# A change to a kernel

A Trainium2 kernel in raw Bass. Each change is traced through the code before it is run; then its result is given, and at the end why.

## The inputs

From the reference program:

~~~python
D_MODEL = 1024
BATCH = 1
SEQ = 256
DEPTH = 2
GRID_W = 64
CTX_LEN = 256
N_MIXERS = 3
N_LAYERS_A = (DEPTH + 2) // N_MIXERS
N_LAYERS_B = (DEPTH + 1) // N_MIXERS
N_LAYERS_C = DEPTH // N_MIXERS
N_MOD = 6
HEAD_DIM = 64
N_HEADS = D_MODEL // (2 * HEAD_DIM)
V_HEAD_DIM = 2 * HEAD_DIM
Q_BLOCK = 128
ROPE_THETA = 10000.0
D_FF = 4 * D_MODEL
HYENA_EMB_DIM = 33
HYENA_FILTER_ORDER = 64
HYENA_SHORT_WIDTH = 3
HYENA_DECAY_TARGET = 1e-2
HYENA_FAST_DECAY_PCT = 0.3
HYENA_SLOW_DECAY_PCT = 1.5
CONV_WIDTH = 31
NORM_EPS = 1e-6
LN_EPS = 1e-5
DEPTH_2 = 1
MIX = D_MODEL // 2
GM_CHUNK = 128
GM_GROUPS = 4
GM_GW = MIX // GM_GROUPS
CONV_WIDTH_2 = 4
LRU_BLOCKS = 8
LRU_BW = MIX // LRU_BLOCKS
LRU_C = 8.0
N_HEADS_2 = 8
HEAD_DIM_2 = MIX // N_HEADS_2
N_KV = 2
HPG = N_HEADS_2 // N_KV
CMP_LEN = 32
CMP_STRIDE = 16
SLC_LEN = 64
SLC_TOPN = 8
WIN = 512
NSA_Q = N_HEADS_2 * HEAD_DIM_2
NSA_KV = N_KV * HEAD_DIM_2
POOL_WINDOWS = (2, 4, 8, 16)
POOL_GROUPS = len(POOL_WINDOWS)
EPS = 1e-6
def setup_inputs(seed=0):
    out = dict(first_inputs(seed))
    for name, value in second_inputs(seed + 1).items():
        if name != "x":
            out[name + "_2"] = value
    return out
def setup_inputs(seed=0):
    import zlib
    import numpy as np
    out = dict(_drawn_inputs(seed))
    spreads = {}
    factors = {'hy_b_short': 2.827,
     'hy_b_out': 29.431,
     'gm_norm_g_2': 32.541,
     'gm_b_2': 27.744,
     'lru_ba_2': 64.0,
     'lru_bx_2': 51.35,
     'cmp_pe_2': 59.614,
     'pool_scale_2': 22.033,
     'router_b_group_2': 56.104,
     'router_b_expert_2': 42.949,
     'final_norm_g_2': 8.366,
     'attn_subln': 3.244,
     'hy_b_in': 4.776,
     'conv_b_2': 6.045,
     'lru_wa_2': 3.603,
     'norm2_g_2': 8.0}
    for name, (base, spread) in spreads.items():
        noise = np.random.default_rng([zlib.crc32(name.encode()), seed]).standard_normal(out[name].shape)
        drawn = base * np.exp(spread * noise) if base else spread * noise
        out[name] = jnp.asarray(drawn.astype(out[name].dtype))
    for name, factor in factors.items():
        out[name] = (out[name] * factor).astype(out[name].dtype)
    return out
~~~

## The kernel

This version passes the check below. Parts that the changes do not touch are left out, as marked.

~~~python
from contextlib import ExitStack
import math
import numpy as np
import concourse.bass as bass
from concourse import mybir
F32 = mybir.dt.float32
F32R = mybir.dt.float32r
ACT = mybir.ActivationFunctionType
ALU = mybir.AluOpType
AX = mybir.AxisListType.X
P = 128
D = 1024
KT = D // P
T = 256
TT = T // P
DFF = 4096
HEADS = 8
RING = 3
CW = 2048
EXPERTS = 16
DENSE = 4
# ... lines 22 to 69 left out
    after = {w: 1 for w in range(12)}
# ... lines 71 to 78 left out
        for _ in range(after.get(w, 0)):
# ... lines 80 to 84 left out
STREAM, AT, MODS = weight_stream()
N_CHUNKS = len(STREAM)
I_QKV, I_AO, I_MLP0, I_HY, I_HO, I_MLP1, I_PROJ, I_BR, I_WO, I_MOE = (AT[w] for w in (0, 12, 16, 48, 60, 64, 96, 112, 136, 140))
# ... lines 88 to 130 left out
def shape_constants():
# ... lines 132 to 141 left out
    first = (p % 32) < 16
# ... lines 143 to 185 left out
def program(nc, A, out):
    n_chunks = N_CHUNKS
    stack = ExitStack()
    sems = {}
    def s(name):
        if name not in sems:
            sems[name] = stack.enter_context(nc.semaphore(name))
        return sems[name]
# ... lines 194 to 204 left out
    def cuts(tag, step):
        n = dict(turns_of[step])[tag]
        return [(c, slice(KT // n * c, KT // n * (c + 1))) for c in range(n)]
    def nth(tag, step, count):
        before = 0
        for t, n in turns_of[step]:
            if t == tag:
                return s(step), before + count
            before += n
        raise KeyError((tag, step))
# ... lines 215 to 239 left out
    def routed(eng, step, n=None):
# ... lines 241 to 258 left out
    with stack:
        def alloc(where, name, shape, dt=F32):
            return where.enter_context(nc.sbuf_tensor(name, [P, *shape], dt))
        raw = alloc(stack, "raw", [RING, CW])
        macc = alloc(stack, "macc", [RING, 256])
        whi = alloc(stack, "whi", [RING, CW], F32R)
        wlo = alloc(stack, "wlo", [RING, CW], F32R)
        h = alloc(stack, "h", [KT, T])
        uhi = alloc(stack, "uhi", [KT, T], F32R)
        ulo = alloc(stack, "ulo", [KT, T], F32R)
        y = alloc(stack, "y", [KT, T])
        with ExitStack() as st:
            sq = alloc(st, "sq", [KT, T])
        slot_out = alloc(stack, "slot_out", [2, D], F32R)
        std = alloc(stack, "std", [T])
        rstd = alloc(stack, "rstd", [T])
        par = alloc(stack, "par", [NPAR])
        con = alloc(stack, "con", [NCONST])
        modv = alloc(stack, "modv", [96, 2])
        coef = alloc(stack, "coef", [10, KT])
        small = alloc(stack, "small", [64])
# ... lines 280 to 285 stand in the diff
            kbuf = alloc(st, "kbuf", [HEADS, 2 * T])
            vbuf = alloc(st, "vbuf", [4, D])
            with ExitStack() as st2:
# ... lines 289 to 338 left out
        with ExitStack() as st:
# ... lines 340 to 345 left out
            wrhi = alloc(st, "wrhi", [KT, 20], F32R)
            wrlo = alloc(st, "wrlo", [KT, 20], F32R)
# ... lines 348 to 359 left out
            first_chunk = st.enter_context(nc.sbuf_tensor("first_chunk", [P, EXPERTS], mybir.dt.int32))
            ranked = alloc(st, "ranked", [4, EXPERTS])
            weigh2 = alloc(st, "weigh2", [TT, ROUTED, 2], F32R)
# ... lines 363 to 369 stand in the diff
            xlo = alloc(st, "xlo", [KT, T], F32R)
        def pcol(name, a=0, k=None):
            c0, n = PCOL[name]
            return par[:, c0 + a:c0 + (a + k if k else n)]
# ... lines 374 to 377 left out
        def over_tiles(x, n):
            return x.unsqueeze(1).to_broadcast([P, n, x.shape[1]])
        def over_cols(x, w):
            return x.unsqueeze(2).to_broadcast([P, x.shape[1], w])
        def f32(x):
            return x.bitcast(F32)
        def mod_scale(layer, part, who):
            return modv[:, layer * 48 + part * 8:layer * 48 + part * 8 + 8, who]
# ... lines 386 to 402 left out
        pair_x = ((xhi, xlo), (uhi, ulo))
# ... lines 404 to 413 left out
        cmp_t = sq[0:NCMP].rearrange("p a c -> p (a c)").rearrange("p (u q) -> p u q", u=16)
        cmp_p = sq[:, 0, 0:2 * HEADS * NCMP].rearrange("p (t h n) -> p t h n", t=TT, h=HEADS)
        nsa_e = mixb[:, 0:4, :].rearrange("p (a b) k -> p a b k", a=2)
        nsa_t = mixb[:, 4:8, :]
# ... lines 418 to 424 stand in the diff
        @block.sync
        def _(sp):
            W = A["weights"]
# ... lines 428 to 449 left out
            for x in range(1, EXPERTS):
                chunk = sp.value_load(first_chunk[0:1, x - 1:x], min_val=I_MOE, max_val=expert_at(EXPERTS - 1))
# ... lines 452 to 458 left out
            for c, part in cuts("final", "normed"):
                sp.wait_ge(*nth("final", "normed", c + 1))
                sp.dma_start(out[:, part, :], y[:, part, :]).then_inc(s("stored"), 16)
            sp.wait_ge(s("stored"), 16 * len(cuts("final", "normed")))
        @block.gpsimd
        def _(pool):
            pool.wait_ge(s("chunk_used"), I_HY)
# ... lines 466 to 480 left out
            pool.wait_ge(s("chunk_used"), I_MOE)
# ... lines 482 to 485 left out
        def _(pe):
            mm = nc.tensor.matmul
            def three(o, w0, w1, x0, x1, first, last, **kw):
                mm(o, w0, x0, start=first, stop=False, **kw)
                mm(o, w1, x0, start=False, stop=False, **kw)
                return mm(o, w0, x1, start=False, stop=last, **kw)
            def three_rows(mm, o, a0, a1, w0, w1, first, last):
                mm(o, a0, w0, start=first, stop=False)
                mm(o, a0, w1, start=False, stop=False)
                return mm(o, a1, w0, start=False, stop=last)
            def idle_work(bank, n):
                for _ in range(n):
                    mm(ps[:, bank, 0:T], ones, ccol("cos"), start=True, stop=True)
            def weights_ready(i, n=None, step=0):
                pe.wait_ge(s("lo_ready"), up(i + 1, n, step))
            def used(ins):
                ins.then_inc(s("chunk_used"), 1)
            def tiles(i, bank_of, xs, kts=8, width=2, cols=T, k0=0, first=True, last=True, x_wait=None, between=None):
                sl = i % RING
                span = P * width
                for m in range(width):
                    for x_i, (x0, x1) in enumerate(xs):
                        o = bank_of(m, x_i)
                        for k in range(kts):
                            if callable(x_wait):
                                if m == 0:
                                    x_wait(k)
                            elif x_wait and m == 0:
                                tag = x_wait[x_i] if len(xs) > 1 else x_wait
                                for c, part in cuts(tag, "lo"):
                                    if part.start == k:
                                        pe.wait_ge(*nth(tag, "lo", c + 1))
                            w = k * span + m * P
                            ins = three(o, whi[:, sl, w:w + P], wlo[:, sl, w:w + P], x0[:, k0 + k, :], x1[:, k0 + k, :],
                                        first and k == 0, last and k == kts - 1)
# ... lines 521 to 526 stand in the diff
                for x0, x1 in xs:
                    for t0 in range(TT):
                        o = out_of(tt)
                        tt += 1
                        for k in range(KT):
                            w0, w1 = (w[:, sl, k * 256:k * 256 + ncols] for w in (whi, wlo))
                            a0, a1 = (x[:, k, t0 * P:(t0 + 1) * P] for x in (x0, x1))
                            mm(o, a0, w0, start=k == 0, stop=False)
                            mm(o, a0, w1, start=False, stop=False)
                            ins = mm(o, a1, w0, start=False, stop=k == KT - 1)
                return ins
            def modulation(i, q, n=None, step=0, turn=0):
# ... lines 539 to 542 left out
                used(ins)
            def sum_part(tag, bank, c, src=sq):
                _, part = cuts(tag, "squares")[c]
                pe.wait_ge(*nth(tag, "squares", c + 1))
                for k in range(part.start, part.stop):
                    ins = mm(ps[:, bank, 0:T], ones, src[:, k, :], start=k == 0, stop=k == KT - 1)
                if part.stop == KT:
                    ins.then_inc(s("sumsq"), 1)
            def sum_squares(tag, bank, src=sq):
                for c, _ in cuts(tag, "squares"):
                    sum_part(tag, bank, c, src)
# ... lines 554 to 599 left out
            def sum_quarters(tag, bank):
# ... lines 601 to 603 left out
                pe.wait_ge(*nth(tag, "squares", 4))
# ... lines 605 to 614 left out
            for i, g, q in items(I_QKV, I_ATT):
# ... lines 616 to 622 left out
                if g < 4:
                    ins = tiles(i, lambda m, x_i: ps[:, b + m, (1 - x_i) * T:(2 - x_i) * T], [lat, con_x],
                                x_wait=("x", "ctx") if g == 0 else None)
# ... lines 626 to 663 left out
            def spread_head_roots():
                pe.wait_ge(s("o_copied"), HEADS)
                pe.wait_ge(s("mod_drained"), mods_before(I_AO) + 1)
                pe.wait_ge(s("o_rstd"), 1)
                for hd in range(HEADS):
                    ins = mm(ps[:, 4 + hd // 2, (hd % 2) * T:(hd % 2 + 1) * T], ident[0:HEADS, hd:hd + 1].to_broadcast([HEADS, P]),
# ... lines 670 to 682 left out
                if u % 2 == 0 and u < 2 * HEADS:
                    modulation(I_ATT + u // 2, MODS.index(I_ATT + u // 2))
            sum_head_squares(6)
# ... lines 686 to 705 stand in the diff
                        if g is None:
                            modulation(i, q, n, len(body), len(body) - slots)
# ... lines 708 to 714 stand in the diff
                    used(tiles(i0 + len(body) * turns + r, lambda m, _: ps[:, r, m * T:(m + 1) * T], [(uhi, ulo)]))
                pe.wait_ge(*mlp_nth(tag, "free", 16 + slots))
                idle_work(6, 5)
                for i, g, q in items(*out_span(layer)):
# ... lines 719 to 727 left out
                    used(tiles(i, lambda m, _: ps[:, 2 * (m0 % 2) + m, 0:T], [(hid_hi, hid_lo)], k0=8 * kg,
                               first=kg == 0, last=kg == 3))
                sum_quarters(tag, 4)
                idle_work(6, 10)
            mlp(0, "mlp0", I_MLP0)
            def turn_v(j):
# ... lines 734 to 738 left out
                for m in range(2):
                    for t0 in range(TT):
                        ins = nc.tensor.transpose(ps[:, 2 + j % 2, (2 * m + t0) * P:(2 * m + t0 + 1) * P],
# ... lines 742 to 753 stand in the diff
                    filter_taps(0, g - 1)
                if g in (4, 5):
                    filter_spec(0, g - 4)
# ... lines 757 to 760 left out
                    turn_v(g - 6)
                if g in (8, 9):
                    filter_spec(1, g - 8)
# ... lines 764 to 772 stand in the diff
                ins.then_inc(s("vspec"), 1)
            for half in range(2):
                pe.wait_ge(s("yspec_ready"), half + 1)
                for m in range(4):
# ... lines 777 to 783 stand in the diff
            def compress():
                pe.wait_ge(s("blocks_ready"), 1)
                pe.wait_ge(s("cmp_loaded"), 16 * 2)
                for c in range(2):
                    for l in range(CMP_LEN):
                        for g in range(2):
                            a = slice(g * HD, (g + 1) * HD)
# ... lines 791 to 793 left out
            def compress_out():
                pe.wait_ge(s("cmp_gelu"), 1)
                for g in range(2):
                    a = slice(g * HD, (g + 1) * HD)
# ... lines 798 to 802 left out
            def nsa_scores(u):
                j, g, qt = head(u)
                a = slice(g * HD, (g + 1) * HD)
# ... lines 806 to 821 left out
            def nsa_values(u):
# ... lines 823 to 827 left out
                for b in range(2):
                    for k in range(qt + 1):
                        n = b * (qt + 1) + k
                        mm(o, vsw[:, k, b * P + g * HD:b * P + (g + 1) * HD], nsa_t[:, 2 * (u % 2) + n // 2, (n % 2) * P:(n % 2 + 1) * P],
# ... lines 832 to 838 stand in the diff
                    pe.wait_ge(s("proj_drained"), g - 3)
                weights_ready(i)
                if g in (4, 12, 13):
                    ins = by_token(i, lambda tt: ps[:, g % 4, tt * 256:tt * 256 + 256], [u_parts])
# ... lines 843 to 849 stand in the diff
                if g == 4:
                    compress_out()
            def beside(t):
# ... lines 853 to 874 left out
                if t == 6:
                    pe.wait_ge(s("gm_ready"), 1)
                    pe.wait_ge(s("rec_tanh"), 2)
                    for qt in range(2):
                        for g in range(2):
                            a = slice(g * HD, (g + 1) * HD)
# ... lines 881 to 897 left out
            for t in range(24):
# ... lines 899 to 913 left out
                if g < 4:
                    used(tiles(i, lambda m, _: ps[:, 6 + g % 2, m * T:(m + 1) * T], [u_parts], between=mid))
                else:
                    used(tiles(i, lambda m, _: ps[:, 6 + m // 2, (m % 2) * T:(m % 2 + 1) * T], [(yhi, ylo)], kts=MT, width=4, k0=MT * n,
                               between=mid))
                if t in END:
                    attend(END[t])
                beside(t)
            pe.wait_ge(s("nsa_out_hi"), 4)
# ... lines 923 to 938 stand in the diff
                i = expert_at(x) + c
                weights_ready(i)
                used(tiles(i, lambda m, _: ps[:, c, m * T:(m + 1) * T], [u_parts]))
            def dense_down(x, j):
# ... lines 943 to 946 left out
                sl = i % RING
                for m, half in ((0, 0), (2, 0), (0, 1), (1, 0), (1, 1), (2, 1), (3, 0), (3, 1)):
                    pe.wait_ge(s("moe_hid"), 2 * x + half + 1)
                    o = ps[:, 4 + 2 * j + m // 2, (m % 2) * T:(m % 2 + 1) * T]
                    for k in (2 * half, 2 * half + 1):
                        w = k * 512 + m * P
                        ins = three(o, whi[:, sl, w:w + P], wlo[:, sl, w:w + P], ehi[:, k, :], elo[:, k, :], k == 0, k == 3)
                used(ins)
# ... lines 955 to 968 left out
            def spread_row(o, one):
                mm(o, one.to_broadcast([EXPERTS, P]), cbt[0:EXPERTS, 0, :], start=True, stop=False)
                return mm(o, one.to_broadcast([EXPERTS, P]), cbt[0:EXPERTS, 1, :], start=False, stop=True)
# ... lines 972 to 1062 left out
            def slot_rows(r, c):
                i, bank = expert_at(DENSE + r) + c, c // 2
                weights_ready(i)
                sl = i % RING
                o = ps[:, bank, (c % 2) * 256:(c % 2 + 1) * 256]
                x0, x1 = (x[:, :, (r % 2) * P:(r % 2 + 1) * P] for x in pair_x[r // 2 % 2])
# ... lines 1069 to 1088 left out
            def slot_down(r, j):
# ... lines 1090 to 1092 left out
                sl = i % RING
# ... lines 1094 to 1127 left out
        def _(act):
            fn = nc.scalar.activation
            def split(i, n=None, step=0):
                if i >= n_chunks and n is None or i in MODS:
                    return
                sl = i % RING
                if n is None:
                    act.wait_ge(s(f"raw_loaded{raw_slot(i)}"), 16 * raw_loads(i))
                else:
                    act.wait_ge(s(f"raw_loaded{sl}"), up(16 * (i // RING + 1), n, 16 * step // RING))
                if i >= RING:
                    act.wait_ge(s("chunk_used"), up(i - RING + 1, n, step))
                fn(whi[:, sl, :], raw_at(i) if n is None else raw[:, sl, :], ACT.Copy).then_inc(s("hi_ready"), 1)
# ... lines 1141 to 1143 left out
            eps = ccol("eps")
            def squares(tag, src, dst=sq):
                for c, part in cuts(tag, "squares"):
                    fn(dst[:, part, :], src[:, part, :], ACT.Square).then_inc(s("squares"), 1)
            def root_ahead():
                fn(small[:, 60:61], eps, ACT.Sqrt)
            def root(tag, bank):
                act.wait_ge(*nth(tag, "sumsq", 1))
                fn(std[:], ps[:, bank, 0:T], ACT.Sqrt, bias=eps, scale=1.0 / D).then_inc(s("std"), 1)
            def high(tag, src, dst, shift=None):
                for c, part in cuts(tag, "hi"):
                    act.wait_ge(*nth(tag, "normed", c + 1))
                    if shift is None:
                        ins = fn(dst[:, part, :], src[:, part, :], ACT.Copy)
                    else:
                        for k in range(part.start, part.stop):
                            ins = fn(dst[:, k, :], src[:, k, :], ACT.Identity, bias=shift[:, k:k + 1])
                    ins.then_inc(s("hi"), 1)
            def next_squares(tag, prev, dst=sq):
                for c, part in cuts(tag, "squares"):
                    act.wait_ge(*nth(prev, "h", c + 1))
# ... lines 1165 to 1170 stand in the diff
            root("x", 4)
            act.wait_ge(s("ctx_loaded"), 16)
            squares("ctx", ctx, y)
            split(0)
            high("x", y, uhi, mod_scale(0, 0, 0))
            root("ctx", 5)
# ... lines 1177 to 1182 left out
            act.wait_ge(*nth("x", "lo", 4))
# ... lines 1184 to 1186 left out
            for i, g, q in items(I_QKV, I_ATT):
# ... lines 1188 to 1192 left out
                if g < 4:
                    ins = fn(kbuf[:, 2 * g:2 * g + 2, :], ps[:, b:b + 2, :], ACT.Copy)
                elif g < 8:
                    ins = fn(qbuf[:, 2 * (g - 4):2 * (g - 4) + 2, :], ps[:, b, :].rearrange("p (m t) -> p m t", m=2), ACT.Copy)
                else:
                    v0 = (g - 8) * 256
                    ins = fn(vbuf[:, :, v0:v0 + 256], ps[:, b:b + 2, :].rearrange("p b (t c) -> p (b t) c", t=2), ACT.Copy)
# ... lines 1200 to 1203 left out
            def exps(u):
# ... lines 1205 to 1207 left out
                for p in range(2):
                    ins = fn(ebuf[:, u % 2, p, :], ps[:, 2 * (u % 2) + p, :], ACT.Exp, scale=SCALE,
# ... lines 1210 to 1212 left out
            def head_roots():
                act.wait_ge(s("o_sumsq"), 1)
                fn(std[0:HEADS, :], ps[0:HEADS, 0, 0:T], ACT.Sqrt, bias=eps[0:HEADS, :], scale=1.0 / P).then_inc(s("o_std"), 1)
            fn(small[:, 24:26], small[:, 22:24], ACT.Exp).then_inc(s("lam_exps"), 1)
            for u in range(2 * HEADS + 4):
                if u < 2 * HEADS:
                    exps(u)
                if 2 <= u <= 2 * HEADS + 1:
# ... lines 1221 to 1224 left out
                    fn(atb[:, (v // 2) % 2, :, (v % 2) * P:(v % 2 + 1) * P], ps[:, 4 + v % 2, :].rearrange("p (k q) -> p k q", k=4),
                       ACT.Copy).then_inc(s("att_copied"), 1)
                if u % 2 == 0 and u < 2 * HEADS:
                    split(I_ATT + u // 2 + RING)
                if u >= 5 and u % 2:
# ... lines 1230 to 1232 left out
                    fn(obuf[:, hd, :], ps[:, 6, 0:T], ACT.Copy).then_inc(s("o_copied"), 1)
            root_ahead()
            head_roots()
            for c in range(4):
                act.wait_ge(s("o_normed"), c + 1)
                fn(uhi[:, 2 * c:2 * c + 2, :], obuf[:, 2 * c:2 * c + 2, :], ACT.Copy).then_inc(s("o_hi"), 1)
# ... lines 1239 to 1260 left out
            def relu_squared(tag, g, c, n=None, step=0):
# ... lines 1262 to 1267 left out
                fn(dst, r2, ACT.Copy).then_inc(s("mlp_hid_hi"), 1)
# ... lines 1269 to 1304 left out
            def store_spec(half, kind):
                act.wait_ge(s("filter_spec"), 2 * half + kind + 1)
                fn(spec[:, 2 * kind:2 * kind + 2, half * 512:half * 512 + 512],
                   ps[:, SPEC_BANK[half, kind]:SPEC_BANK[half, kind] + 2, :], ACT.Copy).then_inc(s("spec_stored"), 1)
            def turned(j):
                act.wait_ge(s("v_turned"), j + 1)
                fn(vtok[:, :, 2 * j * P:(2 * j + 2) * P].rearrange("p t (m c) -> p m t c", m=2),
                   ps[:, 2 + j % 2, :].rearrange("p (m t c) -> p m t c", m=2, t=TT), ACT.Copy).then_inc(s("vtok_stored"), 1)
# ... lines 1313 to 1315 left out
            act.wait_ge(*nth("hy_in", "lo", 4))
            act.dma_start(y[:].rearrange("p a c -> p (a c)"), A["decay"].rearrange("p t c -> p (t c)")).then_inc(s("decay_loaded"), 16)
            for g in range(12):
# ... lines 1319 to 1323 left out
                first = (16, 8, 0)[g // 4] + 2 * (g % 4)
                for m in range(2):
                    ins = fn(zpad[:, g % 2, m, 1:T + 1], ps[:, g % 2, m * T:(m + 1) * T], ACT.Identity, bias=pcol("hy_b_in", first + m, 1))
                ins.then_inc(s("hy_drained"), 1)
# ... lines 1328 to 1335 left out
            for half in range(2):
                a = slice(4 * half, 4 * half + 4)
                act.wait_ge(*nth("hy", "normed", half + 1))
                fn(uhi[:, a, :], hv[:, a, :], ACT.Copy).then_inc(s("hi"), 1)
# ... lines 1340 to 1346 left out
            def part(name, b, src):
                act.wait_ge(s(name + "_ready"), 1)
                fn(yhi[:, b:b + MT, :], src, ACT.Copy).then_inc(s(name + "_hi"), 1)
# ... lines 1350 to 1353 left out
            fn(lru[:, 1, :], lru[:, 0, :], ACT.Exp, scale=-1.0).then_inc(s("lam_exp"), 1)
            for g in range(16):
# ... lines 1356 to 1362 left out
                elif g == 1:
                    fn(ksw[:], halves(src), ACT.Copy).then_inc(s("proj_drained"), 1)
                elif g in (2, 3):
                    fn(qn[:, a, :], halves(src), ACT.Copy).then_inc(s("proj_drained"), 1)
                elif g == 4:
                    fn(vsw[:], halves(src), ACT.Copy).then_inc(s("proj_drained"), 1)
                elif g == 5:
                    fn(gates[:], halves(src)[:, :, 0:24], ACT.Tanh, scale=0.5).then_inc(s("proj_drained"), 1)
                elif g in (6, 7):
                    fn(rec[:, a, 3:3 + T], halves(src), ACT.Copy).then_inc(s("proj_drained"), 1)
                elif g in (8, 9):
                    fn(gate[:, a, :], halves(src), ACT.Gelu_apprx_tanh).then_inc(s("proj_drained"), 1)
                elif g in (10, 11):
                    fn(xd[:, a, 16:16 + T], halves(src), ACT.Copy).then_inc(s("proj_drained"), 1)
# ... lines 1377 to 1385 left out
                if g == 5:
                    act.wait_ge(s("cmp_out"), 1)
                    fn(kc[:, 0:NCMP], ps[:, 5, 0:NCMP], ACT.Copy)
                    fn(vc[0:NCMP, :].rearrange("p (g d) -> p g d", g=2), ps[0:NCMP, 6:8, 0:HD], ACT.Copy).then_inc(s("cmp_stored"), 1)
# ... lines 1390 to 1393 left out
            fn(sm[:, 2:4], sm[:, 0:2], ACT.Sqrt, bias=eps, scale=1.0 / MIX).then_inc(s("v_std"), 1)
            def beside(t):
# ... lines 1396 to 1408 left out
                if t == 3:
# ... lines 1410 to 1412 left out
                    fn(mixb[:, 0:4, :], mixb[:, 0:4, :], ACT.Exp, scale=-1.0).then_inc(s("decay_ready"), 1)
# ... lines 1414 to 1418 left out
                if t == 6:
                    act.wait_ge(s("cmp_shifted"), 1)
                    fn(cmp_p, cmp_p, ACT.Exp, scale=SCALE).then_inc(s("cmp_exp"), 1)
                if t == 8:
                    act.wait_ge(s("cmp_turned"), 1)
                    fn(cmp_t, ps[0:NCMP, 0:4, :].rearrange("p b (u q) -> p (b u) q", u=4), ACT.Copy).then_inc(s("cmp_t_ready"), 1)
            def attend(u):
                if u < 16:
# ... lines 1427 to 1430 left out
                    for b in range(2):
                        w = 4 * (u % 2) + b
                        ins = fn(nsa_e[:, u % 2, b, 0:(qt + 1) * P], ps[:, u % 2, b * T:b * T + (qt + 1) * P], ACT.Exp, scale=SCALE,
                                 bias=sm[:, 8 + w:9 + w], accum_out=sm[:, 16 + w:17 + w])
                    ins.then_inc(s("nsa_exps"), 1)
                if 2 <= u <= 17:
# ... lines 1437 to 1441 left out
                    fn(nsa_t[:, 2 * (v % 2):2 * (v % 2) + n // 2, :].rearrange("p a c -> p (a c)"), ps[:, 2 + v % 2, 0:n * P], ACT.Copy)\
                        .then_inc(s("nsa_copied"), 1)
                if u >= 7 and (u - 3) % 4 == 0 or u == 19:
                    j = (u - 3) // 4 - 1
                    act.wait_ge(s("nsa_out"), 4 * j + 4)
                    fn(yhi[:, slot_of[2] + j, :], ps[:, 4 + j % 2, 0:T], ACT.Copy).then_inc(s("nsa_out_hi"), 1)
            for t in range(24):
# ... lines 1449 to 1453 left out
                if g < 4:
                    if n:
                        act.wait_ge(s("gated_free"), 2 * n - 1 + g // 2)
                    fn(gated[:, 2 * g:2 * g + 2, :], halves(ps[:, 6 + g % 2, :]), ACT.Tanh, scale=0.5).then_inc(s("mg_tanh"), 1)
# ... lines 1458 to 1464 left out
            for c, part in cuts("merged", "hi"):
                act.wait_ge(*nth("merged", "normed", c // 2 + 1))
                fn(uhi[:, part, :], y[:, part, :], ACT.Copy, scale=0.5).then_inc(s("hi"), 1)
            for g in range(4):
                product(I_WO + g)
                if g:
                    split(I_WO + g - 1 + RING)
# ... lines 1472 to 1480 stand in the diff
            fn(ro[:, 2], ro[:, 1], ACT.Exp).then_inc(s("group_exp"), 1)
            act.wait_ge(s("top_gap"), 1)
            fn(ro[:, 12, :, 0:1], ro[:, 11, :, 0:1], ACT.Exp).then_inc(s("top_exp"), 1)
# ... lines 1484 to 1488 left out
            def expert_high(x, j):
                act.wait_ge(s("moe_weighted"), 2 * x + j + 1)
                fn(ehi[:, 2 * j:2 * j + 2, :], hmid[:, 2 * j:2 * j + 2, :], ACT.Copy).then_inc(s("moe_hi"), 1)
            def gathered_high(p, c):
                act.wait_ge(s("gathered"), 4 * p + c + 1)
                fn(pair_x[p % 2][0][:, 2 * c:2 * c + 2, :], halves(ps[:, piece_bank(p, c), :]), ACT.Copy).then_inc(s("x_hi"), 1)
            for x in range(DENSE):
# ... lines 1496 to 1498 left out
                if x == 0:
                    fn(pick[0:EXPERTS, :], ident[0:EXPERTS, 0:EXPERTS], ACT.Copy)
                    act.wait_ge(*routed("pe", "combine_turned"))
                    fn(cbt[0:EXPERTS, 0, :], ps[0:EXPERTS, 5, 0:T], ACT.Copy).then_inc(s("routed_by_act"), 1)
                silu(x, 1)
                split(c0 + 1 + RING)
                if x == 0:
                    act.wait_ge(*routed("pe", "places_turned"))
                    fn(placet[0:EXPERTS, :], ps[0:EXPERTS, 5, T:2 * T], ACT.Copy).then_inc(s("routed_by_act"), 1)
                split(c0 + 2 + RING)
                if x == 0:
                    act.wait_ge(*routed("pe", "dense_spread"))
                    fn(comb[:, 0, :], ps[:, 5, 0:T], ACT.Copy)
                    fn(comb[:, 1:3, :], halves(ps[:, 7, :]), ACT.Copy).then_inc(s("routed_by_act"), 1)
                for j in range(2):
                    expert_high(x, j)
# ... lines 1515 to 1521 stand in the diff
                    for b in range(4):
                        act.wait_ge(*routed("pe", "inputs_turned", b))
                        fn(utok_hi[:, b // 2, (b % 2) * 512:(b % 2 + 1) * 512], ps[:, b, :], ACT.Copy).then_inc(s("routed_by_act"), 1)
# ... lines 1525 to 1529 left out
            for r in range(ROUTED):
# ... lines 1531 to 1538 left out
                fn(slot_hi, ps[:, 2, :].rearrange("p (f s) -> p f s", f=4), ACT.Copy).then_inc(s("moe_hi"), 1)
# ... lines 1540 to 1543 left out
                for j in range(2):
                    product(c0 + 4 + j)
                    fn(slot_y[0][:, 512 * j:512 * j + 512], ps[:, 2 + j, :], ACT.Copy).then_inc(s("y_hi"), 1)
# ... lines 1547 to 1549 left out
            root("final", 0)
        @block.vector
        def _(dve):
            tt, ts, stt = nc.vector.tensor_tensor, nc.vector.tensor_scalar, nc.vector.scalar_tensor_tensor
            chain = Chain(dve, "dve_chain")
            def split(i, n=None, step=0):
                if i >= n_chunks and n is None:
                    return
                sl = i % RING
                if i in MODS:
                    weigh(i, n, step)
                    return
                dve.wait_ge(s("hi_ready"), up(weights_up_to(i), n, weights_up_to(i + step) - weights_up_to(i)))
                tt(wlo[:, sl, :], raw_at(i) if n is None else raw[:, sl, :], f32(whi[:, sl, :]), ALU.subtract).then_inc(s("lo_ready"), 1)
            def weigh(i, n, step):
                sl = i % RING
                dve.wait_ge(s(f"raw_loaded{sl}"), up(16 * (i // RING + 1), n, 16 * step // RING))
# ... lines 1567 to 1588 left out
            def low(tag, src, hi, lo, shift=None):
                for c, part in cuts(tag, "lo"):
                    dve.wait_ge(*nth(tag, "hi", c + 1))
# ... lines 1592 to 1596 left out
                    ins.then_inc(s("lo"), 1)
            def prenorm(tag, src, dst, gain):
                if tag != "x":
                    dve.wait_ge(*nth(tag, "std", 1))
                    chain(nc.vector.reciprocal(rstd[:], std[:]))
                for c, part in cuts(tag, "normed"):
                    for k in range(part.start, part.stop):
                        ins = stt(dst[:, k, :], src[:, k, :], gain[:, k:k + 1], rstd[:], ALU.mult, ALU.mult)
                    ins.then_inc(s("normed"), 1)
            def add_quarter(tag, c):
                if c:
                    dve.wait_ge(*nth(tag, "squares", c + 1))
# ... lines 1609 to 1611 left out
            def postnorm(tag, slot):
                dve.wait_ge(*nth(tag, "std", 1))
                chain(nc.vector.reciprocal(rstd[:], std[:]))
                marks = []
                def add(c, part):
                    dve.wait_ge(chain.sem, marks[c])
                    tt(h[:, part, :], h[:, part, :], y[:, part, :], ALU.add).then_inc(s("h"), 1)
# ... lines 1619 to 1632 left out
            for j in range(4):
# ... lines 1634 to 1644 left out
                if j == 2:
                    dve.wait_ge(*nth("x", "std", 1))
# ... lines 1647 to 1649 left out
            tt(modv[:, 0:START_TILES, :], ps[:, 7, 0:2 * START_TILES].rearrange("p (m w) -> p m w", m=START_TILES),
               over_cols(pcol("b_mod", 0, START_TILES), 2), ALU.add).then_inc(s("mod_drained"), 1)
# ... lines 1652 to 1654 left out
            dve.wait_ge(*nth("ctx", "sumsq", 1))
# ... lines 1656 to 1712 left out
            chain(ts(small[:, 27:28], pcol("subln"), 1.0 - LAM_INIT, None, ALU.mult))
# ... lines 1714 to 1721 left out
            modulated(I_AO)
            gate_of(2, pcol("mix_post", 0, 8), 0, 2)
            scale_of(3, pcol("mlp_pre", 0, 8), 0, 4)
            dve.wait_ge(s("o_std"), 1)
            nc.vector.reciprocal(rstd[0:HEADS, :], std[0:HEADS, :]).then_inc(s("o_rstd"), 1)
            def normed_heads(c):
                a = slice(2 * c, 2 * c + 2)
# ... lines 1729 to 1731 left out
            def low_heads(c):
                a = slice(2 * c, 2 * c + 2)
                dve.wait_ge(s("o_hi"), c + 1)
                tt(ulo[:, a, :], obuf[:, a, :], f32(uhi[:, a, :]), ALU.subtract).then_inc(s("o_lo"), 1)
# ... lines 1736 to 1738 left out
                    low_heads(c - 1)
            low_heads(3)
            for g in range(3):
# ... lines 1742 to 1759 stand in the diff
                    for i, g, q in body:
                        if g is not None:
                            low_squared(tag, g, g, n, slots)
# ... lines 1763 to 1766 left out
                for r in range(rest):
                    low_squared(tag, r, slots * turns + r)
                    split(i0 + len(body) * turns + r + RING)
# ... lines 1770 to 1778 left out
                gate_of(4, pcol("mlp_post", 8 * layer, 8), layer, 5)
                postnorm(tag, 4)
                split(last_out(layer) + RING)
                late.extend(range(last_out(layer) + 1, out_span(layer)[1]))
            mlp(0, "mlp0", I_MLP0)
            def short_conv(g):
                first = (16, 8, 0)[g // 4] + 2 * (g % 4)
                a = slice(2 * (g % 4), 2 * (g % 4) + 2)
                dst = (hv[:, a, :], hx1[:], hx0[:, a, :])[g // 4]
                dve.wait_ge(s("hy_drained"), g + 1)
                if 5 <= g <= 7:
                    dve.wait_ge(s("v_ready"), g - 4)
                for m in range(2):
                    ins = ts(dst[:, m, :], zpad[:, g % 2, m, 0:T], pcol("hy_w_short", first + m, 1), pcol("hy_b_short", first + m, 1),
                             ALU.mult, ALU.add)
                chain(ins)
                for tap in (1, 2):
                    for m in range(2):
                        ins = stt(dst[:, m, :], zpad[:, g % 2, m, tap:T + tap], pcol("hy_w_short", 24 * tap + first + m, 1), dst[:, m, :],
# ... lines 1798 to 1848 left out
            for half in range(2):
                for m in range(4):
# ... lines 1851 to 1853 left out
                    ins.then_inc(s("conv_taken"), 1)
                dve.wait_ge(s("conv_taken"), 4 * half + 4)
# ... lines 1856 to 2038 left out
            for t in range(24):
# ... lines 2040 to 2043 left out
                if g >= 4:
                    a = slice(4 * (g - 4), 4 * (g - 4) + 4)
# ... lines 2046 to 2063 left out
            for c, part in cuts("merged", "lo"):
                dve.wait_ge(*nth("merged", "hi", c + 1))
                stt(ulo[:, part, :], y[:, part, :], 0.5, f32(uhi[:, part, :]), ALU.mult, ALU.subtract).then_inc(s("lo"), 1)
            split(I_WO + RING - 1)
            for g in range(4):
                dve.wait_ge(s("chunk_used"), I_WO + g + 1)
                a = slice(2 * g, 2 * g + 2)
                ins = tt(h[:, a, :], h[:, a, :], halves(ps[:, g, :]), ALU.add)
                ins.then_inc(s("h"), 1)
# ... lines 2073 to 2081 stand in the diff
                return ro[:, k, :, 0:n]
            def wide(x, n=4):
                return x.to_broadcast([P, TT, n])
            def first_of(dst, src, top, tmp, tmp_top):
                chain(tt(row(tmp), src, wide(top), ALU.is_equal))
                chain(tt(row(tmp), row(tmp), order4[:].unsqueeze(1).to_broadcast([P, TT, 4]), ALU.mult))
# ... lines 2088 to 2090 left out
            chain(tt(lg[:], ps[:, 4, 0:64].rearrange("p (t c) -> p t c", t=2)[:, :, 0:20], rb[:].unsqueeze(1).to_broadcast([P, TT, 20]), ALU.add))
# ... lines 2092 to 2152 left out
            def tokens_of_slots(b, bank):
                dve.wait_ge(*routed("pe", "places_spread", b))
                ts(selt[:, 2 * b:2 * b + 2, :], halves(ps[:, bank, :]), mcol("own"), None, ALU.is_equal).then_inc(s("routed_by_dve"), 1)
            def gathered_low(p, c):
                dve.wait_ge(s("x_hi"), 4 * p + c + 1)
                a = slice(2 * c, 2 * c + 2)
                hi, lo = pair_x[p % 2]
                tt(lo[:, a, :], halves(ps[:, piece_bank(p, c), :]), f32(hi[:, a, :]), ALU.subtract).then_inc(s("x_lo"), 1)
# ... lines 2161 to 2234 left out
def laid_out(x):
# ... lines 2236 to 2238 left out
    for i, (name, lead, r0, rows, cols) in enumerate(STREAM):
        m = a[name][lead]
        lo, n = cols[0], len(cols)
# ... lines 2242 to 2280 left out
    aps = {n: nc.dram_tensor(n + "_in", v.shape, mybir.dt.from_np(v.dtype), kind="ExternalInput").ap()
           for n, v in arrays.items()}
# ... lines 2283 to 2287 left out
~~~

## The check

Each version is built for the chip and then run in the instruction-level simulator with its race detector on. The run must end, and the outputs must be finite and agree with the reference within bounds. A version can fail by a data race, a semaphore race, a deadlock, NaN or inf, wrong values, a read of memory that it has not written, or a refusal by the build. The simulator fills memory that was never written with NaN and refuses most reads of bytes that still belong to an earlier tile.

## Change 1, to the kernel above

~~~diff
--- before.py
+++ after.py
@@ -280,6 +280,7 @@
         cvec = alloc(stack, "cvec", [KT, 2])
         csil = alloc(stack, "csil", [KT, 2])
         hdn = alloc(stack, "hdn", [T])
+        zero = alloc(stack, "zero", [1], F32R)
         ps = stack.enter_context(nc.psum_tensor("ps", [P, 8, 512], F32))
         with ExitStack() as st:
             qbuf = alloc(st, "qbuf", [HEADS, T])
@@ -363,7 +364,6 @@
             slot_w = alloc(st, "slot_w", [ROUTED])
             utok_hi = alloc(st, "utok_hi", [TT, D], F32R)
             utok_lo = alloc(st, "utok_lo", [TT, D], F32R)
-            zero = alloc(st, "zero", [1], F32R)
             sel = alloc(st, "sel", [TT, ROUTED, P], F32R)
             selt = alloc(st, "selt", [ROUTED, T], F32R)
             xhi = alloc(st, "xhi", [KT, T], F32R)
@@ -418,7 +418,7 @@
         slot_of = {n: MT * b for b, n in enumerate(BRANCH_ORDER)}
         TAPS_BANK = {(0, 0): 2, (0, 1): 4, (1, 0): 4, (1, 1): 6}
         SPEC_BANK = {(0, 0): 6, (0, 1): 2, (1, 0): 6, (1, 1): 4}
-        CONV_BANKS = ((2, 3, 4, 5), (6, 7, 0, 1))
+        CONV_BANKS = ((4, 5, 0, 1), (6, 7, 2, 3))
         MID = {t: (2 * (t - 9) if t < 15 else t - 3) for t in range(9, 22)}
         END = {**{t: 2 * (t - 9) + 1 for t in range(9, 15)}, 21: 19}
         block = stack.enter_context(nc.Block())
@@ -521,6 +521,29 @@
                     if between and m == width // 2 - 1:
                         between()
                 return ins
+            def by_parts(step, tag, k):
+                for c, part in cuts(tag, step):
+                    if part.start == k:
+                        pe.wait_ge(*nth(tag, step, c + 1))
+            def open_bank(o, w):
+                mm(o, w, zero[:].to_broadcast([P, o.shape[1]]), start=True, stop=False)
+            def tiles_hi_first(i, bank, x0, x1, hi_part, lo_part):
+                sl = i % RING
+                o = [ps[:, bank, m * T:(m + 1) * T] for m in range(2)]
+                wk = lambda w, k, m: w[:, sl, k * 256 + m * P:k * 256 + (m + 1) * P]
+                open_bank(ps[:, bank, :], wk(whi, 0, 0))
+                for k in range(KT):
+                    hi_part(k)
+                    for m in range(2):
+                        mm(o[m], wk(whi, k, m), x0[:, k, :], start=False, stop=False)
+                        mm(o[m], wk(wlo, k, m), x0[:, k, :], start=False, stop=False)
+                for k in range(KT):
+                    lo_part(k)
+                    for m in range(2):
+                        ins = mm(o[m], wk(whi, k, m), x1[:, k, :], start=False, stop=k == KT - 1 and m == 1)
+                return ins
+            def stage_first(i, bank, tag):
+                return tiles_hi_first(i, bank, uhi, ulo, lambda k: by_parts("hi", tag, k), lambda k: by_parts("lo", tag, k))
             def by_token(i, out_of, xs, ncols=256):
                 sl = i % RING
                 tt = 0
@@ -686,20 +709,22 @@
             sum_head_squares(7).then_inc(s("o_sumsq"), 1)
             idle_work(3, 8)
             spread_head_roots()
-            def head_parts(k):
-                if k % 2 == 0:
-                    pe.wait_ge(s("o_lo"), k // 2 + 1)
-            def out_rows(tag, i0, xs=(uhi, ulo), x_wait=None):
+            def head_parts(step):
+                def wait(k):
+                    if k % 2 == 0:
+                        pe.wait_ge(s(step), k // 2 + 1)
+                return wait
+            def out_rows(tag, i0, first):
                 for g in range(4):
                     weights_ready(i0 + g)
-                    used(tiles(i0 + g, lambda m, _: ps[:, g, m * T:(m + 1) * T], [xs], x_wait=x_wait if g == 0 else None))
+                    used(tiles(i0 + g, lambda m, _: ps[:, g, m * T:(m + 1) * T], [(uhi, ulo)]) if g else first(i0))
                 sum_quarters(tag, 4)
-            idle_work(3, 6)
-            out_rows("post0", I_AO, x_wait=head_parts)
+            idle_work(3, 4)
+            out_rows("post0", I_AO, lambda i: tiles_hi_first(i, 0, uhi, ulo, head_parts("o_hi"), head_parts("o_lo")))
             idle_work(6, 10)
             def mlp(layer, tag, i0):
                 sum_squares(tag + "_in", 5)
-                idle_work(6, 13)
+                idle_work(6, 9)
                 slots, turns, rest, body = mlp_plan(layer)
                 with pe.Fori(0, turns) as n:
                     for i, g, q in body:
@@ -708,7 +733,7 @@
                             continue
                         pe.wait_ge(*mlp_nth(tag, "free", up(g + 1, n, slots)))
                         weights_ready(i, n, len(body))
-                        used(tiles(i, lambda m, _: ps[:, g, m * T:(m + 1) * T], [(uhi, ulo)], x_wait=tag + "_in" if g == 0 else None))
+                        used(tiles(i, lambda m, _: ps[:, g, m * T:(m + 1) * T], [(uhi, ulo)]) if g else stage_first(i, g, tag + "_in"))
                 for r in range(rest):
                     pe.wait_ge(*mlp_nth(tag, "free", slots * turns + r + 1))
                     weights_ready(i0 + len(body) * turns + r)
@@ -742,12 +767,12 @@
                                                   hv[:, 2 * j + m, t0 * P:(t0 + 1) * P], ident)
                 ins.then_inc(s("v_turned"), 1)
             sum_squares("hy_in", 5)
-            idle_work(6, 13)
+            idle_work(6, 9)
             for g in range(12):
                 if g >= 2:
                     pe.wait_ge(s("hy_drained"), g - 1)
                 weights_ready(I_HY + g)
-                used(tiles(I_HY + g, lambda m, _: ps[:, g % 2, m * T:(m + 1) * T], [(uhi, ulo)], x_wait="hy_in" if g == 0 else None))
+                used(tiles(I_HY + g, lambda m, _: ps[:, g % 2, m * T:(m + 1) * T], [(uhi, ulo)]) if g else stage_first(I_HY, 0, "hy_in"))
                 if g == 0:
                     pe.wait_ge(s("mod_drained"), mods_before(I_HY) + 1)
                 if g in (1, 2):
@@ -764,9 +789,9 @@
             pe.wait_ge(s("vtok_stored"), 4)
             for half in range(2):
                 pe.wait_ge(s("spec_stored"), 4)
-                if half:
-                    pe.wait_ge(s("hy_drained"), 12)
                 for k in range(4):
+                    if CONV_BANKS[half][k] == 0:
+                        pe.wait_ge(s("hy_drained"), 12)
                     for t0 in range(TT):
                         ins = mm(ps[:, CONV_BANKS[half][k], :], dft[:, t0, k * P:(k + 1) * P], vtok[:, t0, half * 512:half * 512 + 512],
                                  start=t0 == 0, stop=t0 == 1)
@@ -777,7 +802,8 @@
                     for k in range(4):
                         ins = mm(ps[:, CONV_BANKS[half][m], 0:T], yspec[:, half, k, m * P:(m + 1) * P], idft[:, k, :], start=k == 0, stop=k == 3)
                     ins.then_inc(s("conv"), 1)
-            out_rows("post1", I_HO, x_wait="hy")
+            pe.wait_ge(s("conv_taken"), 4)
+            out_rows("post1", I_HO, lambda i: stage_first(i, 0, "hy"))
             idle_work(6, 13)
             mlp(1, "mlp1", I_MLP1)
             u_parts = (uhi, ulo)
@@ -832,7 +858,7 @@
                            start=n == 0, stop=False)
                 mm(o, vc[0:NCMP, g * HD:(g + 1) * HD], cmp_t[:, qt * 8 + g * 4 + j, :], start=False, stop=True).then_inc(s("nsa_out"), 1)
             sum_squares("mix_in", 5)
-            idle_work(6, 12)
+            idle_work(6, 9)
             for g in range(16):
                 i = I_PROJ + g
                 if g >= 4:
@@ -843,7 +869,7 @@
                 elif g == 5:
                     ins = by_token(i, lambda tt: ps[:, g % 4, tt * 256:tt * 256 + 24], [u_parts], 24)
                 else:
-                    ins = tiles(i, lambda m, _: ps[:, g % 4, m * T:(m + 1) * T], [u_parts], x_wait="mix_in" if g == 0 else None)
+                    ins = tiles(i, lambda m, _: ps[:, g % 4, m * T:(m + 1) * T], [u_parts]) if g else stage_first(i, 0, "mix_in")
                 used(ins)
                 if g == 2:
                     compress()
@@ -923,16 +949,22 @@
             idle_work(3, 16)
             for g in range(4):
                 weights_ready(I_WO + g)
-                used(tiles(I_WO + g, lambda m, _: ps[:, g, m * T:(m + 1) * T], [u_parts], x_wait="merged" if g == 0 else None))
+                used(tiles(I_WO + g, lambda m, _: ps[:, g, m * T:(m + 1) * T], [u_parts]) if g else stage_first(I_WO, 0, "merged"))
             idle_work(6, 3)
             sum_quarters("moe_in", 5)
-            idle_work(6, 14)
-            pe.wait_ge(*nth("moe_in", "lo", 4))
+            idle_work(6, 11)
             pe.wait_ge(s("router_lo"), 1)
-            for t0 in range(TT):
+            open_bank(ps[:, 4, 0:64], whi[:, I_MOE % RING, 0:P])
+            for part in ("hi", "lo"):
                 for k in range(KT):
-                    a0, a1 = (x[:, k, t0 * P:(t0 + 1) * P] for x in u_parts)
-                    ins = three_rows(mm, ps[:, 4, t0 * 32:t0 * 32 + 20], a0, a1, wrhi[:, k, :], wrlo[:, k, :], k == 0, k == KT - 1)
+                    by_parts(part, "moe_in", k)
+                    for t0 in range(TT):
+                        o, a = ps[:, 4, t0 * 32:t0 * 32 + 20], slice(t0 * P, (t0 + 1) * P)
+                        if part == "hi":
+                            mm(o, uhi[:, k, a], wrhi[:, k, :], start=False, stop=False)
+                            mm(o, uhi[:, k, a], wrlo[:, k, :], start=False, stop=False)
+                        else:
+                            ins = mm(o, ulo[:, k, a], wrhi[:, k, :], start=False, stop=k == KT - 1 and t0 == 1)
             ins.then_inc(s("router"), 1)
             pe.wait_ge(*nth("mixed", "h", 4))
             def dense_rows(x, c):
@@ -1165,6 +1197,7 @@
                     fn(dst[:, part, :], h[:, part, :], ACT.Square).then_inc(s("squares"), 1)
             act.wait_ge(s("small_loaded"), 16 * 4)
             fn(csil[:], cvec[:], ACT.Tanh, scale=0.5).then_inc(s("c_tanh"), 1)
+            fn(zero[:], eps, ACT.Copy, scale=0.0)
             act.wait_ge(s("x_loaded"), 16)
             act.wait_ge(s("lam_sums"), 1)
             squares("x", h)
@@ -1472,9 +1505,9 @@
                 part = cuts("moe_in", "squares")[g][1]
                 act.wait_ge(*nth("mixed", "h", g + 1))
                 fn(sq[:, part, :], h[:, part, :], ACT.Square).then_inc(s("squares"), 1)
-            root("moe_in", 5)
             act.wait_ge(s("router_loaded"), 64)
             fn(wrhi[:], wr[:], ACT.Copy).then_inc(s("router_hi"), 1)
+            root("moe_in", 5)
             high("moe_in", y, uhi)
             split(I_WO + 3 + RING)
             act.wait_ge(s("group_shifted"), 1)
@@ -1515,7 +1548,6 @@
                 split(c0 + 3 + RING)
                 if x == 0:
                     act.wait_ge(*routed("dve", "ranked_copied"))
-                    fn(zero[:], eps, ACT.Copy, scale=0.0)
                     fn(weigh2[:, :, :, 0], ranked[:, 2:4, DENSE - 1:EXPERTS - 1], ACT.Copy).then_inc(s("routed_by_act"), 1)
                 split(c0 + 4 + RING)
                 if x == 1:
@@ -1742,18 +1774,20 @@
                 split(I_AO + g + RING)
                 add_quarter("post0", g)
             postnorm("post0", 2)
-            split(I_AO + 3 + RING)
             def low_squared(tag, g, c, n=None, step=0):
                 dve.wait_ge(*mlp_nth(tag, "hid_hi", up(c + 1, n, step)))
                 r2 = sq[:, 2 * g:2 * g + 2, :]
                 a = slice(2 * c, 2 * c + 2) if n is None else bass.ds(n * (2 * step) + 2 * c, 2)
                 tt(hid_lo[:, a, :], r2, f32(hid_hi[:, a, :]), ALU.subtract).then_inc(s("mlp_hidden"), 1)
-            late = []
+            late = [I_AO + 3]
             def mlp(layer, tag, i0):
                 prenorm(tag + "_in", h, y, coef[:, 3])
                 low(tag + "_in", y, uhi, ulo, mod_scale(layer, 3, 0))
                 slots, turns, rest, body = mlp_plan(layer)
                 dve.drain().then_inc(s("mlp_hidden"), slots)
+                for i in late:
+                    split(i + RING)
+                late.clear()
                 with dve.Fori(0, turns) as n:
                     mods = len(body) - slots
                     chain.enter(n, mods * (KT - 1))
@@ -2073,9 +2107,9 @@
                 if g < 3:
                     split(I_WO + g + RING)
                     add_quarter("moe_in", g)
-            prenorm("moe_in", h, y, pcol("norm2"))
             dve.wait_ge(s("router_hi"), 1)
             tt(wrlo[:], wr[:], f32(wrhi[:]), ALU.subtract).then_inc(s("router_lo"), 1)
+            prenorm("moe_in", h, y, pcol("norm2"))
             low("moe_in", y, uhi, ulo)
             split(I_WO + 3 + RING)
             def row(k, n=4):
~~~

### Trace

1. Hunks in diff order.
 - `zero` ([P,1] F32R) moves from the late scope to `stack`.
 - `CONV_BANKS` goes from (2,3,4,5),(6,7,0,1) to (4,5,0,1),(6,7,2,3).
 - New PE helpers `by_parts`, `open_bank`, `tiles_hi_first` and `stage_first` are added.
 - `head_parts` now takes a semaphore name, and `out_rows` takes a `first` function. Idle counts change.
 - The first tile of mlp, hy, proj and WO uses `stage_first`.
 - The `hy_drained` wait moves to the write of bank 0, and `conv_taken >= 4` is added before HO.
 - The router is rewritten on bank 4, columns 0:64.
 - ACT writes `zero` near its start, and `root("moe_in", 5)` follows `router_hi`.
 - The late `zero` write goes.
 - On DVE, `split(I_AO + 3 + RING)` moves into mlp through `late`, and `router_lo` precedes `prenorm`.

2. Is `zero` written before it is read? ACT issues `fn(zero[:], eps, ACT.Copy, scale=0.0)` after `small_loaded >= 64`. The load of `con` is in left-out lines; four small loads are awaited there and none is named. The first PE read is in the AO tile, after `pe.wait_ge(s("o_copied"), HEADS)`. Those increments come from ACT instructions far later in a strict FIFO, so the write is closed. The late routed reads now see the same value, since nothing else printed writes that name, and `routed_by_act` stays on the `weigh2` copy.

3. Does the layout hold? `zero` adds 4 bytes to the permanent set and removes them from the late scope. It comes before `kbuf`, so it shares bytes with no scoped buffer. F32R needs 4-byte starts, which 4 bytes of growth keeps.

4. Are the accumulation bits right in `tiles_hi_first`? `open_bank(ps[:, bank, :], ...)` multiplies by `zero` broadcast to 512 columns with `start=True`. By the PSUM page of the Trainium skill, it clears the bank's bits in the written quadrants, then sets and overwrites all 512 columns with 0. Everything later has `start=False`. At k=0, m=0, `whi*uhi` and `wlo*uhi` add into 0:256; m=1 adds into 256:512. At k=7 the second loop ends with `whi*ulo`, and stop is set only for m=1. The same page gives the last flag no observable effect on hardware, so there the m=0 half is complete too. The three products match `three`. Width 512 fits one bank, and `whi` is finite because `weights_ready` precedes the tile.

5. Can a first tile read early parts? `by_parts("hi", tag, k)` waits for the cut starting at k. For "hy" the ACT loop increments `hi` twice, on parts of four k's, and the cut count comes from the same table. The lo loop waits likewise. For AO, `o_hi` is waited to 1, 2, 3, 4 at k=0, 2, 4, 6, and ACT writes `uhi[:, 2c:2c+2]` with each increment. `o_lo` behaves the same.

6. `open_bank` runs before any hi wait. Is bank 0 free at each site?
 - AO: ACT reads bank 0 in `head_roots`. It gives `o_std`, then DVE gives `o_rstd`, and PE waited `o_rstd >= 1` in `spread_head_roots`. Closed.
 - mlp: the `free` wait precedes. Closed.
 - hy and mix: `sum_squares` waits squares of `h`, which ACT issues after taking the previous output banks. Closed.
 - HO: conv half 0 now holds banks 4,5,0,1. `conv_taken >= 4` says DVE took all four. Closed.
 - WO: `nsa_out_hi >= 4` is waited, and the last such copy follows the score exps. Any use of bank 0 in the left-out `beside` code at t=22 or 23 cannot be seen.

7. Do the new convolution banks collide? Before half 0, `vtok_stored >= 4` frees 2 and 3 and `spec_stored >= 4` frees 2 to 7. Writes go 4, 5, then a wait for `hy_drained >= 12` before 0 and 1, whose last reader is the ACT drain of g=10 and g=11. Half 1 writes 6, 7, 2, 3, all already free. In the inverse, half 0 waits `yspec_ready` 1 and half 1 waits 2. HO tiles g=2,3 write banks 2 and 3 only after g=0 waited the final hi of "hy", which needs its second norm. `sum_quarters` on bank 4 is later still. Pairs (4,5), (0,1), (6,7), (2,3) stay contiguous; the left-out readers cannot be checked further.

8. Could the new waits deadlock? `hy_drained` 12 needs the projections already issued by PE. `conv_taken` 4 needs conv half 0, also already issued. Neither depends on a later PE instruction.

9. Does delaying the AO split starve PE? DVE splits `I_AO+3..I_AO+5` inside the g loop, then `I_AO+6` in mlp before its Fori. The first mlp tile is `I_AO+4` or thereabouts, so it is ready. The `lo_ready` order is unchanged: nothing between splits another chunk. `late.clear()` empties the list before `late.extend` adds the next ones. For mlp1 the list was consumed in left-out lines; a consumer that left entries would now repeat splits.

10. Router, weights: `open_bank(ps[:, 4, 0:64], whi[:, I_MOE % RING, 0:P])` needs that `whi` slot written. ACT splits `I_WO+1+RING`, which is `I_MOE`, at g=2. DVE waits `hi_ready` for it before it reaches `router_lo`, and PE waits `router_lo`. The slot is overwritten only after `chunk_used` of `I_MOE`, later on PE. Closed.

11. Router, sums: columns 0:20 and 32:52 both lie in the opened 0:64. Each k adds hi×wrhi, hi×wrlo and later lo×wrhi for both t0. The increment is on the last matmul, after all eight lo waits. PE matmuls complete in order, as the tensor page states.

12. Router, ordering: ACT waits `router_loaded`, signals `router_hi`, then runs `root`. DVE waits `router_hi`, signals `router_lo`, then waits std. No cycle: the pool side waits at most `chunk_used` of I_MOE, reached before this. ACT had waited `h` part 4 before writing `wrhi`, so earlier-scope readers on DVE are done.

13. The riskiest new access is bank 0 being opened ahead of the hi wait. At HO it is closed by `pe.wait_ge(s("conv_taken"), 4)`, elsewhere by the waits of step 6. The remaining doubts are unseen lines: the loads behind `small_loaded`, the consumer of `late`, and `beside`. No printed line gives a fault, so the forecast is a pass.

Verdict before the run: it passes the check (chance of passing: 80 in 100).

### Result

The version passed the check. It also gave the right result on a Trainium2 chip.

## Why change 1 passed

A near version failed with a data race:

~~~text
PsumBankConflict: PSUM bank conflict (core 0): DVE READ(ps) and the earlier PE WRITE(ps) both use PSUM bank 0, partitions 0-31, and nothing orders them: the earlier instruction is PE instruction #3779 and engine DVE is only synchronized with PE instructions through #3764.
Prior Instruction I-4514 :  PE Matmult out=[dt.float32@ps_set:[[4096, 128], [1, 256]]] in=[dt.float32r@uhi_set+512:[[2048, 128], [1, 256]], dt.float32r@wlo_set+512:[[6144, 128], [1, 128]]] start_tensor_calc=False stop_tensor_calc=False tile_size=(128, 128) tile_position=(0, 0) 
[cut]
~~~

From that version to this one:

~~~diff
--- before.py
+++ after.py
@@ -419,5 +419,5 @@
         TAPS_BANK = {(0, 0): 2, (0, 1): 4, (1, 0): 4, (1, 1): 6}
         SPEC_BANK = {(0, 0): 6, (0, 1): 2, (1, 0): 6, (1, 1): 4}
-        CONV_BANKS = ((2, 3, 4, 5), (6, 7, 0, 1))
+        CONV_BANKS = ((4, 5, 0, 1), (6, 7, 2, 3))
         MID = {t: (2 * (t - 9) if t < 15 else t - 3) for t in range(9, 22)}
         END = {**{t: 2 * (t - 9) + 1 for t in range(9, 15)}, 21: 19}
@@ -790,7 +790,7 @@
             for half in range(2):
                 pe.wait_ge(s("spec_stored"), 4)
-                if half:
-                    pe.wait_ge(s("hy_drained"), 12)
                 for k in range(4):
+                    if CONV_BANKS[half][k] == 0:
+                        pe.wait_ge(s("hy_drained"), 12)
                     for t0 in range(TT):
                         ins = mm(ps[:, CONV_BANKS[half][k], :], dft[:, t0, k * P:(k + 1) * P], vtok[:, t0, half * 512:half * 512 + 512],
@@ -803,4 +803,5 @@
                         ins = mm(ps[:, CONV_BANKS[half][m], 0:T], yspec[:, half, k, m * P:(m + 1) * P], idft[:, k, :], start=k == 0, stop=k == 3)
                     ins.then_inc(s("conv"), 1)
+            pe.wait_ge(s("conv_taken"), 4)
             out_rows("post1", I_HO, lambda i: stage_first(i, 0, "hy"))
             idle_work(6, 13)
~~~

The easiest place to break is the first HO tile. `open_bank` writes bank 0 before any wait on a part of "hy", and the `uhi` products follow as soon as its early parts are ready, while DVE may still be reading convolution results from `ps`.

The near version had `CONV_BANKS` = ((2, 3, 4, 5), (6, 7, 0, 1)) and no `conv_taken` wait. Banks 0 and 1 therefore held m=2 and m=3 of half 1. The first `hi` of "hy" depends only on the first `normed`, so PE could enter bank 0 before DVE had taken half 1.

The message names a DVE read of bank 0 and an earlier PE write taking `uhi` and `wlo` with `start_tensor_calc=False`. That is the `wlo` product of `tiles_hi_first`. The offsets of 512 in `uhi` and `wlo` give k=2, m=0. Counted in matmuls, #3779 is that product if #3764 is the last inverse matmul of half 1, m=2: four matmuls for m=3, one for `open_bank`, eight for k=0 and k=1, and two for k=2 make 15. So DVE was synchronized only through the matmuls that filled bank 0 with m=2, and the DVE read is the half 1, m=2 take.

Now banks 4, 5, 0, 1 belong to half 0, and `pe.wait_ge(s("conv_taken"), 4)` stands before `out_rows`. Four takes mean bank 0 and bank 1 are read out. The forward write into bank 0 keeps its `hy_drained` 12 wait. Half 1's banks 2 and 3 are met only by HO tiles g=2 and g=3, after g=0 has waited every `hi` part.

The deciding rule, from the message and the PSUM page, is that two engines on one bank and quadrant must be ordered.

The trace in hindsight. The forecast was right. Steps 6 and 7 decided it: `conv_taken` 4 covers banks 0 and 1, and the second `hi` of "hy" covers banks 2 and 3. The near version's conflict in bank 0 is the hazard that step 13 ranked riskiest. One detail is false: step 11 speaks of eight `lo` waits, but the replaced line waited `nth("moe_in", "lo", 4)` for the whole of `ulo`, so there are four parts, and `by_parts` waits four times over the eight k's. Its conclusion stands, since the last matmul still follows the last of those waits.

Among the steps resting on left-out lines: step 2 (which load `small_loaded` covers), step 6 (`beside` at the last t, and how the quarters are taken), step 7 (the readers of the convolution banks) and step 9 (the consumer of `late`). The pass settles these for the checker. The chip run gave the right result, but a right result alone does not prove each ordering.

To carry over. When a matmul group is made to open its PSUM bank before its last inputs are ready, list the engines still reading that bank from the previous stage. Check that a wait on those reads, not on the first input part, precedes the opening write.
